# A change to a kernel

A Trainium2 kernel in raw Bass. Each change is traced through the code before it is run; then its result is given, and at the end why.

## The inputs

From the reference program:

~~~python
D_MODEL = 1024
BATCH = 1
SEQ = 1024
DEPTH = 2
POOL_WIDTH = 512
POOL_WINDOWS = (2, 4, 8, 16)
POOL_GROUP = POOL_WIDTH // len(POOL_WINDOWS)
CONV_WIDTH = 512
CONV_K = 3
AB_IN = 2 * POOL_WIDTH + 4 * CONV_WIDTH
AB_MIX = POOL_WIDTH + CONV_WIDTH
MLA_HEADS = 16
QK_NOPE = 64
QK_ROPE = 32
V_HEAD = 64
Q_LORA = 768
KV_LORA = 256
QK_HEAD = QK_NOPE + QK_ROPE
MLA_WIDTH = MLA_HEADS * V_HEAD
C_IN = Q_LORA + KV_LORA + QK_ROPE + MLA_WIDTH
ROPE_THETA = 10000.0
Q_BLOCK = 128
EPS = 1e-6
N_EVEN = (DEPTH + 1) // 2
N_ODD = DEPTH // 2
kernel_name = "hybrid_pool_shortconv_mla_trunk"
_drawn_inputs = setup_inputs
def setup_inputs(seed: int = 0) -> dict:
    key = jax.random.key(seed)
    ks = jax.random.split(key, 17)
    nrm = jax.random.normal
    f32 = jnp.float32
    x = nrm(ks[0], (BATCH, SEQ, D_MODEL), f32)
    offset = jax.random.randint(ks[1], (BATCH, 1), 0, 1024, dtype=jnp.int32)
    positions = (offset + jnp.arange(SEQ, dtype=jnp.int32)[None, :]).astype(jnp.int32)
    return {
        "x": x,
        "positions": positions,
        "norm_ab": 1.0 + 0.02 * nrm(ks[2], (N_EVEN, D_MODEL), f32),
        "w_in_ab": nrm(ks[3], (N_EVEN, D_MODEL, AB_IN), f32) * D_MODEL ** -0.5,
        "pool_w": nrm(ks[4], (N_EVEN, len(POOL_WINDOWS), POOL_GROUP, POOL_GROUP), f32) * POOL_GROUP ** -0.5,
        "pool_scale": 1.0 + 0.1 * nrm(ks[5], (N_EVEN, POOL_WIDTH), f32),
        "conv_w": nrm(ks[6], (N_EVEN, CONV_K, CONV_WIDTH), f32) * CONV_K ** -0.5,
        "w_out_ab": nrm(ks[7], (N_EVEN, AB_MIX, D_MODEL), f32) * AB_MIX ** -0.5,
        "norm_c": 1.0 + 0.02 * nrm(ks[8], (N_ODD, D_MODEL), f32),
        "w_in_c": nrm(ks[9], (N_ODD, D_MODEL, C_IN), f32) * D_MODEL ** -0.5,
        "q_lat_norm": 1.0 + 0.02 * nrm(ks[10], (N_ODD, Q_LORA), f32),
        "w_uq": nrm(ks[11], (N_ODD, Q_LORA, MLA_HEADS * QK_HEAD), f32) * Q_LORA ** -0.5,
        "kv_lat_norm": 1.0 + 0.02 * nrm(ks[12], (N_ODD, KV_LORA), f32),
        "w_ukv": nrm(ks[13], (N_ODD, KV_LORA, MLA_HEADS * (QK_NOPE + V_HEAD)), f32) * KV_LORA ** -0.5,
        "q_head_norm": 1.0 + 0.02 * nrm(ks[14], (N_ODD, QK_HEAD), f32),
        "k_head_norm": 1.0 + 0.02 * nrm(ks[15], (N_ODD, QK_HEAD), f32),
        "w_out_c": nrm(ks[16], (N_ODD, MLA_WIDTH, D_MODEL), f32) * MLA_WIDTH ** -0.5,
    }
def setup_inputs(seed=0):
    import zlib
    import numpy as np
    out = dict(_drawn_inputs(seed))
    spreads = {}
    factors = {'norm_ab': 3.122,
     'norm_c': 8.0,
     'q_lat_norm': 8.0,
     'kv_lat_norm': 8.0,
     'q_head_norm': 8.0,
     'k_head_norm': 8.0}
    for name, (base, spread) in spreads.items():
        noise = np.random.default_rng([zlib.crc32(name.encode()), seed]).standard_normal(out[name].shape)
        drawn = base * np.exp(spread * noise) if base else spread * noise
        out[name] = __import__('jax').numpy.asarray(drawn.astype(out[name].dtype))
    for name, factor in factors.items():
        out[name] = (out[name] * factor).astype(out[name].dtype)
    return out
~~~

## The kernel

This version passes the check below. Parts that the changes do not touch are left out, as marked.

~~~python
from contextlib import ExitStack
import concourse.bass as bass
import numpy as np
from concourse import mybir
F32 = mybir.dt.float32
F32R = mybir.dt.float32r
I32 = mybir.dt.int32
ACT = mybir.ActivationFunctionType
ALU = mybir.AluOpType
AX_X = mybir.AxisListType.X
P = 128
BANK = 512
S = 1024
D = 1024
NT = S // P
NK = D // P
# ... lines 17 to 21 left out
HEADS, NOPE, ROPE, VH = 16, 64, 32, 64
QKH = NOPE + ROPE
HALF = ROPE // 2
Q_LORA, KV_LORA = 768, 256
KQ, KKV = Q_LORA // P, KV_LORA // P
Q_COLS = HEADS * QKH
KV_COLS = HEADS * (NOPE + VH)
# ... lines 29 to 32 left out
SCALE = float(QKH) ** -0.5
MASKED = -1e30
PAIRS = HEADS // 2
# ... lines 36 to 41 stand in the diff
    def __call__(self, ins):
        self.n += 1
# ... lines 44 to 52 left out
def three_passes(nc, out, w_hi, w_lo, a_hi, a_lo, first, last):
    nc.tensor.matmul(out, w_hi, a_hi, start=first, stop=False)
    nc.tensor.matmul(out, w_hi, a_lo, start=False, stop=False)
    return nc.tensor.matmul(out, w_lo, a_hi, start=False, stop=last)
def phase(nc, name):
    ctx = ExitStack()
    def sb(n, shape, dt=F32):
        return ctx.enter_context(nc.sbuf_tensor(f"{name}_{n}", shape, dt))
    def ps(n, shape):
        return ctx.enter_context(nc.psum_tensor(f"{name}_{n}", shape, F32))
    def sem(n):
        return ctx.enter_context(nc.semaphore(f"{name}_{n}"))
    return ctx, sb, ps, sem
def constants(nc, ident, mask):
    ctx, sb, ps, sem = phase(nc, "const")
# ... lines 68 to 83 left out
def mixers(nc, x, gamma, w_in, pool_w, pool_scale, conv_w, ident, act_hi, act_lo, y, w_out, w_next, w_next_in):
    ctx, sb, ps, sem = phase(nc, "mix")
    with ctx:
        w = sb("w", [P, 2, NK, P])
        w_hi = sb("w_hi", [P, 2, NK, P], F32R)
        w_lo = sb("w_lo", [P, 2, NK, P], F32R)
# ... lines 90 to 111 left out
        proj = ps("proj", [P, 2, S])
# ... lines 113 to 118 left out
        turned, act_high, act_done = sem("turned"), sem("act_high"), sem("act_done")
        small = [sem(f"small{n}") for n in range(3)]
        hi_done, lo_done, proj_ready, evacuated = sem("hi_done"), sem("lo_done"), sem("proj_ready"), sem("evacuated")
# ... lines 122 to 124 left out
        dest = [u, za, hb, bb, cb, zb]
        w_rows = w_in.rearrange("(k p) n -> p k n", p=P)
        with nc.Block() as block:
            @block.sync
            def _(sp):
# ... lines 130 to 134 left out
                def load(m, j, col):
                    sp.wait_ge(lo_done, m + 1)
                    sp.dma_start(w[:, j % 2], w_rows[:, :, col]).then_inc(w_loaded[j % 2], 16)
                for j in range(2, 6):
                    load(j, j, slice(j * MIX, j * MIX + P))
                for k in range(NK):
                    sp.dma_start(w_next[:, k, :], w_out[k * P:(k + 1) * P, :]).then_inc(w_next_in[k], 16)
                with sp.Fori(1, GROUPS) as g:
                    for j in range(6):
                        load(6 * g + j, j, bass.ds(sp.snap(g * P + j * MIX), P))
            @block.gpsimd
# ... lines 146 to 151 stand in the diff
                def square(t):
                    act.wait_ge(x_in[t], 16)
                    if t:
                        act.wait_ge(squared, t)
                    nc.scalar.activation(squares[:], x_sb[:, t, :], ACT.Square,
                                         accum_out=ss[:, t:t + 1]).then_inc(squared, 1)
                def act_tile(t):
                    act.wait_ge(turned, t + 1)
                    nc.scalar.activation(act_hi[:, :, t * P:(t + 1) * P], tp[:, t % 2], ACT.Copy).then_inc(act_high, 1)
# ... lines 161 to 166 left out
                def high(m):
                    act.wait_ge(w_loaded[m % 2], 16 * (m // 2 + 1))
                    act.wait_ge(proj_ready, m + 1)
# ... lines 170 to 184 stand in the diff
                    if 1 <= m < N - 1:
                        high(m + 1)
# ... lines 187 to 189 left out
                    nc.scalar.activation(dest[m % 6][:], proj[:, m % 2], ACT.Silu if m % 6 in (1, 5) else ACT.Copy
                                         ).then_inc(evacuated, 1)
                    if m % 6 == 0:
                        nc.scalar.activation(pw_hi[:], pw[:, m // 6], ACT.Copy).then_inc(pw_high, 1)
            @block.vector
            def _(dve):
                link = Chain(dve, chain)
                def low(m):
                    dve.wait_ge(hi_done, m + 1)
                    nc.vector.tensor_tensor(w_lo[:, m % 2], w[:, m % 2], f32(w_hi[:, m % 2]),
                                            ALU.subtract).then_inc(lo_done, 1)
# ... lines 201 to 208 stand in the diff
                def norm(t):
                    nc.vector.scalar_tensor_tensor(xn[:, t % 2], x_sb[:, t, :], rstd[:, t:t + 1], gam[:],
                                                   ALU.mult, ALU.mult).then_inc(normed, 1)
                def act_low(t):
                    dve.wait_ge(act_high, t + 1)
# ... lines 214 to 232 stand in the diff
                def pool_sums(g):
                    win = WINDOWS[g]
                    src, n = u, 0
                    step = 1
                    while step < win:
                        dst = sums[:, n % 2]
                        link(nc.vector.tensor_tensor(dst[:, step:], src[:, step:], src[:, :S - step], ALU.add))
                        link(nc.vector.tensor_copy(dst[:, :step], src[:, :step]))
                        src, n, step = dst, n + 1, 2 * step
# ... lines 242 to 249 left out
                    nc.vector.tensor_tensor(d_lo[:], other, f32(d_hi[:]), ALU.subtract).then_inc(d_ready, 1)
# ... lines 251 to 279 left out
                def transpose(t):
                    pe.wait_ge(normed, t + 1)
                    pe.wait_ge(act_done, t + 1)
                    for k in range(NK):
                        last = nc.tensor.transpose(tp[:, t % 2, k], xn[:, t % 2, k * P:(k + 1) * P], ident[:])
                    last.then_inc(turned, 1)
# ... lines 286 to 324 left out
class Weights:
    def __init__(self, nc, keep, name):
        self.nc = nc
        self.w = keep.enter_context(nc.sbuf_tensor(f"{name}_w", [P, 2, NK, P], F32))
        self.w_hi = keep.enter_context(nc.sbuf_tensor(f"{name}_w_hi", [P, 2, NK, P], F32R))
        self.w_lo = keep.enter_context(nc.sbuf_tensor(f"{name}_w_lo", [P, 2, NK, P], F32R))
        self.w_loaded = [keep.enter_context(nc.semaphore(f"{name}_w_loaded{n}")) for n in range(2)]
        self.hi_done = keep.enter_context(nc.semaphore(f"{name}_hi_done"))
        self.lo_done = keep.enter_context(nc.semaphore(f"{name}_lo_done"))
    def load(self, sp, w_in, m, slot, col):
        sp.wait_ge(self.lo_done, m + 1)
        sp.dma_start(self.w[:, slot], w_in.rearrange("(k p) n -> p k n", p=P)[:, :, col]).then_inc(
            self.w_loaded[slot], 16)
    def high(self, act, m, proj_ready=None):
# ... lines 339 to 341 left out
        self.nc.scalar.activation(self.w_hi[:, m % 2], self.w[:, m % 2], ACT.Copy).then_inc(self.hi_done, 1)
    def low(self, dve, m):
        dve.wait_ge(self.hi_done, m + 1)
        self.nc.vector.tensor_tensor(self.w_lo[:, m % 2], self.w[:, m % 2], f32(self.w_hi[:, m % 2]),
                                     ALU.subtract).then_inc(self.lo_done, 1)
def output_projection(nc, name, features, res_dram, dest, w, w_hi, w_lo, w_in, norm=None, following=None):
    ctx, sb, ps, sem = phase(nc, name)
    with ctx:
        a_hi = sb("a_hi", [P, 2, NK, P], F32R)
# ... lines 351 to 357 stand in the diff
        stored = [sem(f"stored{n}") for n in range(SLOTS)]
        if norm:
            gamma, ident, act_hi, act_lo = norm
            gam = sb("gamma", [P, D])
# ... lines 362 to 370 left out
            turned, act_high, act_done = sem("turned"), sem("act_high"), sem("act_done")
        with nc.Block() as block:
            @block.sync
            def _(sp):
                def load(t):
                    n = t % SLOTS
                    sp.dma_start(res[:, n, :], res_dram[t * P:(t + 1) * P, :]).then_inc(res_in[n], 16)
# ... lines 378 to 395 left out
            def _(act):
                if norm:
                    act.dma_start(gam[:], gamma.to_broadcast([P, D])).then_inc(gamma_in, 16)
                def split_features(t):
                    act.wait_ge(projected, t + 1)
                    nc.scalar.activation(a_hi[:, t % 2], features[:, :, t * P:(t + 1) * P],
                                         ACT.Copy).then_inc(a_high, 1)
                split_features(0)
# ... lines 404 to 418 stand in the diff
                        following[1].high(act, t - 2)
            @block.vector
            def _(dve):
                dve.sem_inc(added, 2)
                if following:
                    dve.sem_inc(following[1].lo_done, 2)
                def low_features(t):
                    dve.wait_ge(a_high, t + 1)
                    nc.vector.tensor_tensor(a_lo[:, t % 2], features[:, :, t * P:(t + 1) * P],
                                            f32(a_hi[:, t % 2]), ALU.subtract).then_inc(a_done, 1)
                low_features(0)
                for k in range(NK):
# ... lines 431 to 443 stand in the diff
                    if norm:
                        one = slice(t, t + 1)
                        dve.wait_ge(squared, t + 1)
                        link(nc.vector.tensor_scalar(ms[:, one], ss[:, one], 1.0 / D, EPS, ALU.mult, ALU.add))
# ... lines 448 to 453 stand in the diff
                                                ALU.subtract).then_inc(act_done, 1)
                    if following and t in (2, 3):
                        following[1].low(dve, t - 2)
            @block.tensor
            def _(pe):
                def transpose(t):
                    pe.wait_ge(normed, t + 1)
                    if t:
                        pe.wait_ge(act_done, t)
                    for k in range(NK):
                        last = nc.tensor.transpose(tp[:, k], xn[:, k * P:(k + 1) * P], ident[:])
                    last.then_inc(turned, 1)
                pe.sem_inc(projected, 2)
                for t in range(NT):
                    pe.wait_ge(a_done, t + 1)
                    pe.wait_ge(added, t + 1)
                    for k in range(NK):
                        if t == 0:
                            pe.wait_ge(w_done, k + 1)
                        if norm and t and k == NK - 2:
                            transpose(t - 1)
                        for c in range(2):
                            cols = slice(c * BANK, (c + 1) * BANK)
# ... lines 477 to 486 stand in the diff
        gam = sb("gam", [P, KQ + KKV])
        squares = sb("squares", [P, S])
        sq = sb("sq", [P, 2, S])
        krt = sb("krt", [P, S])
# ... lines 491 to 501 left out
        kr = sb("kr", [P, NT, ROPE])
# ... lines 503 to 509 stand in the diff
        small_in = [sem(f"small_in{n}") for n in range(3)]
        proj_ready, evacuated = sem("proj_ready"), sem("evacuated")
# ... lines 512 to 514 left out
        LAT = KQ + KKV
        N = LAT + 1 + NK
        with nc.Block() as block:
            @block.sync
            def _(sp):
# ... lines 520 to 522 left out
                for k in range(KKV):
                    sp.dma_start(w_next[:, k, :], w_ukv[k * P:(k + 1) * P, :]).then_inc(w_next_in[k], 16)
# ... lines 525 to 529 left out
            def _(pool):
# ... lines 531 to 534 left out
                for n, m in enumerate([1, 2, 3, 4, 5, 7]):
                    if n:
                        pool.wait_ge(summed, n)
                    pool.wait_ge(squared, m + 1)
                    total = sq[:, 0 if m < KQ else 1, :]
# ... lines 540 to 552 stand in the diff
                act.wait_ge(gam_in[1], 16)
                for m in range(N):
                    if 1 <= m < N - 1:
                        weights.high(act, m + 1, proj_ready)
                    act.wait_ge(proj_ready, m + 3)
                    src = proj[:, m % 2]
                    if m < LAT:
# ... lines 560 to 567 left out
                        nc.scalar.activation(sq_dst, src, ACT.Square).then_inc(squared, 1)
# ... lines 569 to 575 left out
            def _(dve):
# ... lines 577 to 617 left out
                link(nc.vector.tensor_tensor(k_rope[:, :, :HALF], prod[:, 0], prod[:, 1], ALU.subtract))
                link(nc.vector.tensor_tensor(k_rope[:, :, HALF:], prod[:, 2], prod[:, 3], ALU.add))
                for m in range(LAT + 6, N):
# ... lines 621 to 637 stand in the diff
                    tile(LAT + j, j % 2)
                pe.wait_ge(ones_set, 1)
                pe.wait_ge(summed, LAT - 2)
# ... lines 641 to 655 left out
def _two_pi_parts():
# ... lines 657 to 659 left out
        parts.append(float(np.floor(rest / unit) * unit))
        rest -= parts[-1]
# ... lines 662 to 668 stand in the diff
        STEPS = 2 * NT
        def shared(name, like, blocks, dt):
            return nc.alloc_sbuf_tensor_at(name, [P, blocks, Q_COLS], dt, offset=like)
        at = -(-nc.sbuf_base // 32) * 32
# ... lines 673 to 678 left out
        RING = 4
# ... lines 680 to 701 left out
        projected, squared, v_done = sem("projected"), sem("squared"), sem("v_done")
# ... lines 703 to 708 stand in the diff
        half = KV_COLS // 2
# ... lines 710 to 730 left out
        def rms(n):
            return rms_qkv[:, 1 if n < NT else 0, n % NT:n % NT + 1]
        with nc.Block() as block:
            @block.sync
# ... lines 735 to 756 stand in the diff
                    if n >= 2:
# ... lines 758 to 766 stand in the diff
                    act.wait_ge(w_kv_in[k], 16)
                    for c in range(2):
                        cols = slice(c * half, (c + 1) * half)
                        nc.scalar.activation(w_kv_hi[:, k, cols], w_kv[:, k, cols], ACT.Copy).then_inc(kv_high, 1)
                for n in range(STEPS):
                    if n + 1 < STEPS:
                        split_features(n + 1)
                    if n == NT:
                        for k in range(EARLY, KQ):
                            act.wait_ge(uq_in[k], 16)
                            nc.scalar.activation(late_hi[:, k - EARLY, :], late[:, k - EARLY, :],
                                                 ACT.Copy).then_inc(uq_high, 1)
                    act.wait_ge(projected, n + 3)
# ... lines 780 to 785 left out
                    if n < NT:
                        if n >= 2:
                            act.wait_ge(v_stored[n % 2], 16 * (n // 2))
                        kv = out[:, n % 2].rearrange("p b c -> p (b c)").rearrange("p (h d) -> p h d", h=HEADS)
                        nc.scalar.activation(v[:, n % 2], kv[:, :, NOPE:], ACT.Copy, scale=rms(n)).then_inc(v_done, 1)
                        if n >= RING:
                            act.wait_ge(x_stored[n % RING], 16 * (n // RING))
                        nc.scalar.activation(x[:, n % RING, :, :NOPE], kv[:, :, :NOPE], ACT.Copy,
                                             scale=rms(n)).then_inc(k_done, 1)
# ... lines 795 to 800 stand in the diff
                def low_features(n):
                    dve.wait_ge(a_high, n + 1)
                    src, ks = features(n)
                    nc.vector.tensor_tensor(a_lo[:, n % 2, ks], src, f32(a_hi[:, n % 2, ks]),
                                            ALU.subtract).then_inc(a_done, 1)
                low_features(0)
                for k in range(KKV):
                    for c in range(2):
                        cols = slice(c * half, (c + 1) * half)
                        dve.wait_ge(kv_high, 2 * k + c + 1)
                        nc.vector.tensor_tensor(w_kv_lo[:, k, cols], w_kv[:, k, cols], f32(w_kv_hi[:, k, cols]),
                                                ALU.subtract).then_inc(kv_done, 1)
# ... lines 813 to 882 left out
            def _(pe):
# ... lines 884 to 906 left out
                with pe.Fori(NT // 2, NT) as i:
                    for e in range(2):
                        pe.wait_ge(k_done, NT + 1 + e)
                        pe.wait_ge(scaled, 2 * i + e - 1)
# ... lines 911 to 922 stand in the diff
        neg_max = sb("neg_max", [P, 2, NT])
        total = sb("total", [P, 2, NT])
        inv = sb("inv", [P, 2, NT])
        probs = [[sb(f"probs{c}{e}", [P, 4, (c + 1) * BANK]) for e in range(2)] for c in range(2)]
        pt_hi = sb("pt_hi", [P, 3, BANK], F32R)
        pt_lo = sb("pt_lo", [P, 3, BANK], F32R)
        o_part = sb("o_part", [P, BANK])
        carrier = sb("carrier", [P, 4])
        o_sum = sb("o_sum", [P, 2, BANK])
# ... lines 932 to 938 stand in the diff
        t_high = sem("t_high")
# ... lines 940 to 950 left out
        def is_head(h, n):
            return isinstance(h, int) and h == n
# ... lines 953 to 958 left out
        def slot(h, p):
# ... lines 960 to 971 left out
        def walk(w, Fori):
# ... lines 973 to 1001 left out
            def scores_0(h, e, pair, new_head=True):
# ... lines 1003 to 1006 left out
                w.product(h, e, 0, 0)
                w.turn(h, e, 0, 3)
# ... lines 1009 to 1017 stand in the diff
                    w.gating(h - 1, 1 - e, 1, pair)
# ... lines 1019 to 1055 left out
        class Idle:
# ... lines 1057 to 1059 left out
            def tile(self, h, e, p): pass
            def finish_tiles(self): pass
            def turn(self, h, e, c, j): pass
            def product(self, h, e, c, j): pass
            def output(self, h, e, c): pass
            def gating(self, h, e, c, pair): pass
        def block_cols(c, j):
            return slice(max(0, j - 4 * c) * P, BANK)
        with nc.Block() as block:
            @block.sync
            def _(sp):
# ... lines 1071 to 1083 stand in the diff
                    first = [sp.snap(pair * 2 * width) for _, _, width in parts]
                    sp.wait_ge(s_ready, 20 * pair - 14)
                    load(0, first[0])
                    load(1, first[1])
# ... lines 1088 to 1090 left out
            def _(pool):
# ... lines 1092 to 1098 left out
                    def tile(self, h, e, p):
                        if not is_head(h, 0):
                            pool.wait_ge(gated, 2 * h + (-1, -1, -1, 0, 0, 0, 1, 1)[p])
                        if p >= 2:
                            self.normalise(h, e, p - 2)
                        elif p == 0 and not is_head(h, 0):
                            self.normalise(h - 1, 1 - e, 6)
                            self.normalise(h - 1, 1 - e, 7)
# ... lines 1107 to 1124 left out
                pool.sem_inc(gated, 2)
                walk(Pool(), pool.Fori)
            @block.scalar
            def _(act):
                class Act(Idle):
                    def turn_part(self, n, which, sl, at, e):
                        for c in range(2):
# ... lines 1132 to 1136 left out
                            nc.scalar.activation(t_hi[e][which][0:QKH, cols], s_ps[0:QKH, sl, cols], ACT.Copy,
                                                 scale=1.0 if which else gqk[0:QKH, 1:2]).then_inc(t_high, 1)
                    def turn_q(self, h, e):
                        self.turn_part(2 * h, 0, slot_q(h), ring_q(h), e)
# ... lines 1141 to 1147 stand in the diff
                    def exponentials(self, h, e, p):
                        act.wait_ge(s_free, ring(h, p) + 3)
# ... lines 1150 to 1153 left out
                    def tile(self, h, e, p):
                        if p:
                            self.exponentials(h, e, p - 1)
                        elif not is_head(h, 0):
                            self.exponentials(h - 1, 1 - e, 7)
# ... lines 1159 to 1171 left out
            def _(dve):
                class Dve(Idle):
# ... lines 1174 to 1188 left out
                    def inverse(self, h, e, p, at=None):
# ... lines 1190 to 1192 left out
                        i = TILES[p]
# ... lines 1194 to 1199 stand in the diff
                            self.inverse(h - 1, 1 - e, 6, at)
                        else:
                            dve.wait_ge(s_ready, at + 1)
                            nc.vector.memset(carrier[:, 2 * e + p:2 * e + p + 1], 0.0)
                        i = TILES[p]
                        n = (i + 1) * P
                        nc.vector.tensor_tensor_reduce(probs[i // 4][e][:, i % 4, :n], scores(h, p, 0, n),
                                                       mask[:, S - n:], -SCALE, 3e38, ALU.add, ALU.min,
                                                       neg_max[:, e, i:i + 1]).then_inc(s_free, 1)
                        if p == 0 and not is_head(h, 0):
                            self.inverse(h - 1, 1 - e, 7)
# ... lines 1211 to 1213 left out
                    def turn(self, h, e, c, j):
                        n, cols = 4 * c + j, block_cols(c, j)
                        dve.wait_ge(pt_high, 12 * h + n + 1)
                        nc.vector.tensor_tensor(pt_lo[:, n % 3, cols], pt_ps[:, n % 3, cols],
                                                f32(pt_hi[:, n % 3, cols]), ALU.subtract).then_inc(pt_low, 1)
# ... lines 1219 to 1223 left out
                dve.sem_inc(s_free, 2)
                dve.sem_inc(pt_low, 3)
                dve.sem_inc(o_summed, 1)
                walk(Dve(), dve.Fori)
            @block.tensor
# ... lines 1229 to 1235 stand in the diff
                                                       stage[:, t, e * QKH:(e + 1) * QKH], ident[:])
                            if t == NT // 2 - 1:
# ... lines 1238 to 1243 left out
                    def tile(self, h, e, p):
                        if p == 0:
                            pe.wait_ge(s_free, ring_k(h) + 3)
                        pe.wait_ge(s_free, ring(h, p) + (-1 if alone(h, p) else 1))
                        q_hi, q_lo = t_hi[e][0], t_lo[e][0]
                        k_hi, k_lo = t_hi[e][1], t_lo[e][1]
                        i = TILES[p]
                        qs = slice(i * P, (i + 1) * P)
                        for kc in range(i // 4 + 1):
                            ks = slice(kc * BANK, min((kc + 1) * BANK, (i + 1) * P))
                            last = three_passes(nc, scores(h, p, ks.start, ks.stop), q_hi[0:QKH, qs], q_lo[0:QKH, qs],
                                                k_hi[0:QKH, ks], k_lo[0:QKH, ks], True, True)
                        last.then_inc(s_ready, 1)
# ... lines 1257 to 1265 left out
                    def product(self, h, e, c, j):
                        n, cols = 4 * c + j, block_cols(c, j)
                        pe.wait_ge(pt_low, 12 * h + n + 4)
                        if j == 0:
                            pe.wait_ge(v_low, h + 1)
                            pe.wait_ge(o_summed, 2 * h + c + 1)
                        nc.tensor.matmul(o_ps[:, cols], v2[e][:, j, :], pt_hi[:, n % 3, cols],
                                         start=(j == 0), stop=False)
                        nc.tensor.matmul(o_ps[:, cols], v2[e][:, j, :], pt_lo[:, n % 3, cols], start=False,
                                         stop=(j == 4 * c + 3)).then_inc(pv_done, 1)
                walk(Pe(), pe.Fori)
def a_pair(h, e):
    return (h - e + 2) // 2
def hybrid_trunk(nc, x, positions, norm_ab, w_in_ab, pool_w, pool_scale, conv_w, w_out_ab, norm_c, w_in_c,
                 q_lat_norm, w_uq, kv_lat_norm, w_ukv, q_head_norm, k_head_norm, w_out_c, out):
    x1_d = nc.dram_tensor("x1_scratch", [S, D], F32, kind="Internal").ap()
    q_d = nc.dram_tensor("q_scratch", [S, Q_COLS], F32, kind="Internal").ap()
    k_d = nc.dram_tensor("k_scratch", [S, Q_COLS], F32, kind="Internal").ap()
    v_d = nc.dram_tensor("v_scratch", [S, HEADS * VH], F32, kind="Internal").ap()
    with ExitStack() as keep:
        def sb(n, shape, dt=F32, ctx=keep):
            return ctx.enter_context(nc.sbuf_tensor(n, shape, dt))
        ident = sb("ident", [P, P])
        mask = sb("mask", [P, S])
        gqk = sb("gqk", [P, 2])
        rms_qkv = sb("rms_qkv", [P, 2, NT])
        k_rope_ss = sb("k_rope_ss", [P, NT])
        k_rope = sb("k_rope", [P, NT, ROPE])
        q_tab = sb("q_tab", [P, 4, NT, HALF])
        BIG = NK * S * 4
        base = -(-nc.sbuf_base // 32) * 32
        sb("arena01", [P, 2, NK, S])
        w_out0_in = [keep.enter_context(nc.semaphore(f"w_out0_in{k}")) for k in range(NK)]
# ... lines 1299 to 1305 stand in the diff
            sb("arena23", [P, 2, NK, S], F32, layers)
            w_out0, w_out0_lo = big(0, "w_out0"), big(0, "w_out0_lo", F32R)
            features, act1_lo = big(2, "features"), big(2, "act1_lo", F32R)
            act1_hi = big(3, "act1_hi", F32R)
# ... lines 1310 to 1317 stand in the diff
            w_kv = nc.alloc_sbuf_tensor_at("w_kv", [P, KKV, KV_COLS], F32, offset=w_kv_at)
# ... lines 1319 to 1329 stand in the diff
          "w_in_c", "q_lat_norm", "w_uq", "kv_lat_norm", "w_ukv", "q_head_norm", "k_head_norm", "w_out_c"]
# ... lines 1331 to 1343 left out
~~~

## The check

Each version is built for the chip and then run in the instruction-level simulator with its race detector on. The run must end, and the outputs must be finite and agree with the reference within bounds. A version can fail by a data race, a semaphore race, a deadlock, NaN or inf, wrong values, a read of memory that it has not written, or a refusal by the build. The simulator fills memory that was never written with NaN and refuses most reads of bytes that still belong to an earlier tile.

## Change 1, to the kernel above

~~~diff
--- before.py
+++ after.py
@@ -36,6 +36,8 @@
 TILES = (0, 1, 2, 3, 7, 6, 5, 4)
 def f32(ap):
     return ap.bitcast(F32)
+def by_tile(dram):
+    return dram.rearrange("(t p) c -> p t c", p=P)
 class Chain:
     def __init__(self, eng, sem, base=0):
         self.eng, self.sem, self.base, self.n = eng, sem, base, 0
@@ -146,6 +148,9 @@
             def _(pool):
                 nc.gpsimd.iota(count[:], pattern=[[1, max(WINDOWS)]], base=1, channel_multiplier=0,
                                allow_small_or_imprecise_dtypes=True).then_inc(counted, 1)
+                for m in range(2):
+                    pool.wait_ge(hi_done, m + 1)
+                    nc.gpsimd.tensor_tensor(w_lo[:, m], w[:, m], f32(w_hi[:, m]), ALU.subtract).then_inc(lo_done, 1)
             @block.scalar
             def _(act):
                 act.dma_start(gam[:], gamma.to_broadcast([P, D])).then_inc(gamma_in, 16)
@@ -170,15 +175,13 @@
                     nc.scalar.activation(w_hi[:, m % 2], w[:, m % 2], ACT.Copy).then_inc(hi_done, 1)
                 act.sem_inc(evacuated, 2)
                 high(0)
+                act_tile(0)
                 high(1)
-                square(4)
-                act_tile(0)
-                square(5)
-                act_tile(1)
-                square(6)
-                act_tile(2)
+                for t in range(1, 4):
+                    act_tile(t)
+                    square(t + 3)
                 square(7)
-                for t in range(3, NT):
+                for t in range(4, NT):
                     act_tile(t)
                 act.wait_ge(small[0], 16)
                 for m in range(N):
@@ -201,8 +204,8 @@
                 dve.sem_inc(lo_done, 2)
                 dve.sem_inc(mixed, 1)
                 dve.sem_inc(act_done, 2)
-                def statistics(half):
-                    ts = slice(half * NT // 2, (half + 1) * NT // 2)
+                def statistics(first, end):
+                    ts = slice(first, end)
                     dve.wait_ge(squared, ts.stop)
                     link(nc.vector.tensor_scalar(ms[:, ts], ss[:, ts], 1.0 / D, EPS, ALU.mult, ALU.add))
                     rsqrt(nc, link, rstd[:, ts], tmp[:, ts], ms[:, ts])
@@ -214,19 +217,20 @@
                     cols = slice(t * P, (t + 1) * P)
                     nc.vector.tensor_tensor(act_lo[:, :, cols], tp[:, t % 2], f32(act_hi[:, :, cols]),
                                             ALU.subtract).then_inc(act_done, 1)
-                statistics(0)
+                statistics(0, 2)
                 dve.wait_ge(gamma_in, 16)
                 norm(0)
                 norm(1)
-                low(0)
+                statistics(2, 4)
                 for t in range(NT):
-                    if t == 1:
-                        low(1)
                     act_low(t)
-                    if t == 2:
-                        statistics(1)
-                    if t + 2 < NT:
-                        norm(t + 2)
+                    if t == 3:
+                        statistics(4, NT)
+                        norm(4)
+                    if t >= 3 or t < 2:
+                        nxt = t + 2
+                        if nxt < NT:
+                            norm(nxt)
                 dve.wait_ge(counted, 1)
                 dve.wait_ge(small[1], 16)
                 dve.wait_ge(small[2], 16)
@@ -351,7 +355,7 @@
         a_lo = sb("a_lo", [P, 2, NK, P], F32R)
         SLOTS = 3
         res = sb("res", [P, SLOTS, D])
-        out = ps("out", [P, 2, D])
+        out = following[2] if following else ps("out", [P, 2, D])
         res_in = [sem(f"res_in{n}") for n in range(SLOTS)]
         w_high, w_done, a_high, a_done = sem("w_high"), sem("w_done"), sem("a_high"), sem("a_done")
         projected, added = sem("projected"), sem("added")
@@ -404,15 +408,17 @@
                 for k in range(NK):
                     act.wait_ge(w_in[k], 16)
                     nc.scalar.activation(w_hi[:, k, :], w[:, k, :], ACT.Copy).then_inc(w_high, 1)
+                split_features(1)
                 for t in range(NT):
-                    if t + 1 < NT:
-                        split_features(t + 1)
                     if norm:
                         act.wait_ge(added, t + 3)
                         if t:
                             act.wait_ge(squared, t)
                         nc.scalar.activation(squares[:], res[:, t % SLOTS, :], ACT.Square,
                                              accum_out=ss[:, t:t + 1]).then_inc(squared, 1)
+                    if t + 2 < NT:
+                        split_features(t + 2)
+                    if norm:
                         act.wait_ge(turned, t + 1)
                         nc.scalar.activation(act_hi[:, :, t * P:(t + 1) * P], tp[:], ACT.Copy).then_inc(act_high, 1)
                     if following and t in (2, 3):
@@ -431,13 +437,12 @@
                     dve.wait_ge(w_high, k + 1)
                     nc.vector.tensor_tensor(w_lo[:, k, :], w[:, k, :], f32(w_hi[:, k, :]),
                                             ALU.subtract).then_inc(w_done, 1)
+                low_features(1)
                 if norm:
                     link = Chain(dve, scalars)
                     dve.wait_ge(gamma_in, 16)
                 for t in range(NT):
                     n = t % SLOTS
-                    if t + 1 < NT:
-                        low_features(t + 1)
                     dve.wait_ge(res_in[n], 16 * (t // SLOTS + 1))
                     dve.wait_ge(projected, t + 3)
                     nc.vector.tensor_tensor(res[:, n, :], out[:, t % 2, :], res[:, n, :], ALU.add).then_inc(added, 1)
@@ -448,6 +453,9 @@
                         rsqrt(nc, link, rstd[:, one], tmp[:, one], ms[:, one])
                         nc.vector.scalar_tensor_tensor(xn[:], res[:, n, :], rstd[:, one], gam[:],
                                                        ALU.mult, ALU.mult).then_inc(normed, 1)
+                    if t + 2 < NT:
+                        low_features(t + 2)
+                    if norm:
                         dve.wait_ge(act_high, t + 1)
                         cols = slice(t * P, (t + 1) * P)
                         nc.vector.tensor_tensor(act_lo[:, :, cols], tp[:], f32(act_hi[:, :, cols]),
@@ -477,10 +485,19 @@
                             last = three_passes(nc, out[:, t % 2, cols], a_hi[:, t % 2, k], a_lo[:, t % 2, k],
                                                 w_hi[:, k, cols], w_lo[:, k, cols], k == 0, k == NK - 1)
                     last.then_inc(projected, 1)
-                if norm:
-                    transpose(NT - 1)
+                if following:
+                    early, ps_next = following[1], following[2]
+                    pe.wait_ge(act_done, NT // 2)
+                    for m in range(2):
+                        pe.wait_ge(early.lo_done, m + 3)
+                        pe.wait_ge(added, NT + 1 + m)
+                        for k in range(NK):
+                            if m and k == 3:
+                                transpose(NT - 1)
+                            three_passes(nc, ps_next[:, m, :BANK], early.w_hi[:, m, k], early.w_lo[:, m, k],
+                                         act_hi[:, k, :BANK], act_lo[:, k, :BANK], k == 0, k == NK - 1)
 def latent_projection(nc, w_in, positions, q_lat_g, kv_lat_g, q_head_g, k_head_g, ident, act_hi, act_lo,
-                      latent, gate, rms_qkv, q_tab, k_rope, k_rope_ss, weights, w_ukv, w_next, w_next_in):
+                      latent, gate, rms_qkv, q_tab, k_rope, k_rope_ss, weights, proj, w_ukv, w_next, w_next_in):
     ctx, sb, ps, sem = phase(nc, "lat")
     with ctx:
         w_hi, w_lo, lo_done = weights.w_hi, weights.w_lo, weights.lo_done
@@ -503,7 +520,6 @@
         ktab = sb("ktab", [P, 4, NT, HALF])
         prod = sb("prod", [P, 4, NT, HALF])
         kr2 = sb("kr2", [P, NT, ROPE])
-        proj = ps("proj", [P, 2, S])
         small_ps = ps("small", [P, BANK])
         turned_ps = ps("turned", [P, NT, ROPE])
         gam_in = [sem("gam_in0"), sem("gam_in1")]
@@ -540,13 +556,13 @@
                     nc.gpsimd.tensor_tensor(total, total, squares[:], ALU.add).then_inc(summed, 1)
             @block.scalar
             def _(act):
+                act.sem_inc(evacuated, 2)
                 with nc.allow_non_contiguous_dma(reason="a few scalars per channel or token"):
                     act.dma_start(gam[:, :KQ], q_lat_g.rearrange("(k p) -> p k", p=P)).then_inc(gam_in[0], 16)
                     act.dma_start(gam[:, KQ:], kv_lat_g.rearrange("(k p) -> p k", p=P)).then_inc(gam_in[1], 16)
                     act.dma_start(pos_i[:], positions.rearrange("(t p) -> p t", p=P)).then_inc(small_in[0], 16)
                 act.dma_start(head_g[:, 0], q_head_g[:, NOPE:].to_broadcast([P, ROPE])).then_inc(small_in[1], 16)
                 act.dma_start(head_g[:, 1], k_head_g[:, NOPE:].to_broadcast([P, ROPE])).then_inc(small_in[2], 16)
-                act.sem_inc(evacuated, 2)
                 act.wait_ge(reduced, 2)
                 nc.scalar.activation(trig[:], red[:], ACT.Sin).then_inc(trig_done, 1)
                 act.wait_ge(gam_in[0], 16)
@@ -621,17 +637,19 @@
                     weights.low(dve, m)
             @block.tensor
             def _(pe):
-                def tile(m, slot):
+                def tile(m, slot, chunks=range(2)):
                     pe.wait_ge(lo_done, m + 3)
                     pe.wait_ge(evacuated, m + 1)
-                    for c in range(2):
+                    for c in chunks:
                         for k in range(NK):
                             cols = slice(c * BANK, (c + 1) * BANK)
                             last = three_passes(nc, proj[:, slot, cols], w_hi[:, slot, k], w_lo[:, slot, k],
                                                 act_hi[:, k, cols], act_lo[:, k, cols], k == 0, k == NK - 1)
                     last.then_inc(proj_ready, 1)
                 pe.sem_inc(proj_ready, 2)
-                with pe.Fori(0, LAT // 2) as i:
+                for m in range(2):
+                    tile(m, m, (1,))
+                with pe.Fori(1, LAT // 2) as i:
                     for e in range(2):
                         tile(2 * i + e, e)
                 for j in range(3):
@@ -662,7 +680,7 @@
     return parts + [float(np.float32(rest))]
 TWO_PI = _two_pi_parts()
 def head_projections(nc, w_kv, w_kv_lo, w_kv_at, w_kv_in, w_uq, latent, rms_qkv, q_tab, k_rope, k_rope_ss,
-                     q_head_g, k_head_g, gqk, q_d, k_d, v_d, q_stored):
+                     q_head_g, k_head_g, gqk, q_d, k_d, v_d, q_stored, stages, loaded):
     ctx, sb, ps, sem = phase(nc, "heads")
     with ctx:
         EARLY = KQ - 2
@@ -703,6 +721,7 @@
         k_done = sem("k_done")
         chain, reduced, scaled = sem("chain"), sem("reduced"), sem("scaled")
         turned, multiplied, half_read = sem("turned"), sem("multiplied"), sem("half_read")
+        q_first, q_copied = sem("q_first"), sem("q_copied")
         x_stored = [sem(f"x_stored{e}") for e in range(RING)]
         g_in, g_made = [sem("g_in0"), sem("g_in1")], sem("g_made")
         v_stored = [sem(f"v_stored{e}") for e in range(2)]
@@ -735,22 +754,32 @@
             def _(sp):
                 for k in range(EARLY):
                     sp.dma_start(uq[:, k, :], w_uq[k * P:(k + 1) * P, :]).then_inc(uq_in[k], 16)
+                with nc.allow_non_contiguous_dma(reason="a few scalars per channel"):
+                    sp.dma_start(gqk[0:QKH, 0:1], q_head_g.rearrange("a d -> d a")).then_inc(g_in[0], 16)
+                    sp.dma_start(gqk[0:QKH, 1:2], k_head_g.rearrange("a d -> d a")).then_inc(g_in[1], 16)
                 for n in range(STEPS):
                     t, e = n % NT, n % 2
+                    if n == STEPS - 1:
+                        for slot in range(RING):
+                            sp.wait_ge(x_stored[slot], 16 * len(range(slot, STEPS - 1, RING)))
+                        for slot in range(2):
+                            sp.wait_ge(v_stored[slot], 16 * (NT // 2))
+                        sp.wait_ge(projected, STEPS + 2)
+                        k_st, q_st, v_st = (stages[name] for name in "kqv")
+                        sp.dma_start(k_st[:], by_tile(k_d)[:, :, :2 * QKH]).then_inc(loaded["k"], 16)
+                        sp.dma_start(q_st[:, :NT - 1], by_tile(q_d)[:, :NT - 1, :2 * QKH]).then_inc(q_first, 16)
+                        sp.dma_start(v_st[:], by_tile(v_d)[:, :, :2 * VH]).then_inc(loaded["v"], 16)
                     sp.wait_ge(turned, n + 1 + (n == STEPS - 1))
                     dest, flat = k_d if n < NT else q_d, x[:, n % RING].rearrange("p h d -> p (h d)")
                     if n == STEPS - 1:
-                        for part, done in ((slice(0, 2 * QKH), q_stored[0]), (slice(2 * QKH, Q_COLS), q_stored[1])):
-                            sp.dma_start(dest[t * P:(t + 1) * P, part], flat[:, part]).then_inc(done, 16)
+                        sp.dma_start(dest[t * P:(t + 1) * P, :], flat).then_inc(q_stored, 16)
                         continue
                     sp.dma_start(dest[t * P:(t + 1) * P, :], flat).then_inc(x_stored[n % RING], 16)
                     if n < NT:
                         sp.dma_start(v_d[t * P:(t + 1) * P, :],
                                      v[:, e].rearrange("p h d -> p (h d)")).then_inc(v_stored[e], 16)
-                for e in range(RING):
-                    sp.wait_ge(x_stored[e], 16 * len(range(e, STEPS - 1, RING)))
-                for e in range(2):
-                    sp.wait_ge(v_stored[e], 16 * (NT // 2))
+                sp.wait_ge(q_first, 16)
+                sp.sem_inc(loaded["q"], 16)
             @block.scalar
             def _(act):
                 def split_features(n):
@@ -758,9 +787,6 @@
                         act.wait_ge(projected, n + 1)
                     src, ks = features(n)
                     nc.scalar.activation(a_hi[:, n % 2, ks], src, ACT.Copy).then_inc(a_high, 1)
-                with nc.allow_non_contiguous_dma(reason="a few scalars per channel"):
-                    act.dma_start(gqk[0:QKH, 0:1], q_head_g.rearrange("a d -> d a")).then_inc(g_in[0], 16)
-                    act.dma_start(gqk[0:QKH, 1:2], k_head_g.rearrange("a d -> d a")).then_inc(g_in[1], 16)
                 act.sem_inc(k_done, 2)
                 split_features(0)
                 for k in range(KKV):
@@ -795,6 +821,10 @@
                     if 1 <= n <= EARLY:
                         act.wait_ge(uq_in[n - 1], 16)
                         nc.scalar.activation(uq_hi[:, n - 1, :], uq[:, n - 1, :], ACT.Copy).then_inc(uq_high, 1)
+                act.wait_ge(turned, STEPS + 1)
+                nc.scalar.activation(stages["q"][:, NT - 1], x[:, (STEPS - 1) % RING, :2].rearrange("p h d -> p (h d)"),
+                                     ACT.Copy).then_inc(q_copied, 1)
+                act.wait_ge(q_copied, 1)
             @block.vector
             def _(dve):
                 link = Chain(dve, chain)
@@ -911,12 +941,11 @@
                         step(2 * i + e, e, KQ, 3, uq_ready,
                              lambda k, cc: uq_hi[:, k, cc] if k < EARLY else late_hi[:, k - EARLY, cc],
                              lambda k, cc: uq_lo[:, k, cc] if k < EARLY else late_lo[:, k - EARLY, cc])
-def attention(nc, q_d, k_d, v_d, q_stored, gqk, ident, mask, gate, w_out, w_next, w_next_in):
+def attention(nc, q_d, k_d, v_d, q_stored, gqk, stages, loaded, ident, mask, gate, w_out, w_next, w_next_in):
     ctx, sb, ps, sem = phase(nc, "att")
     with ctx:
-        q_st = sb("q_st", [P, NT, 2 * QKH])
-        k_st = sb("k_st", [P, NT, 2 * QKH])
-        v_st = sb("v_st", [P, NT, 2 * VH])
+        sb("stages_place", [P, NT, 2 * (QKH + QKH + VH)])
+        q_st, k_st, v_st = (stages[name] for name in "qkv")
         t_hi = [[sb(f"{n}t_hi{e}", [P, S], F32R) for n in "qk"] for e in range(2)]
         t_lo = [[sb(f"{n}t_lo{e}", [P, S], F32R) for n in "qk"] for e in range(2)]
         v2 = [sb(f"v2{e}", [P, NT, 2 * VH], F32R) for e in range(2)]
@@ -932,7 +961,6 @@
         s_ps = ps("s_ps", [P, 2, S])
         pt_ps = ps("pt_ps", [P, 3, BANK])
         o_ps = ps("o_ps", [P, BANK])
-        loaded = [sem(f"loaded_{n}") for n in "qkv"]
         s_ready = sem("s_ready")
         s_free = sem("s_free")
         half_ready = sem("half_ready")
@@ -1009,9 +1037,9 @@
                 w.product(h, e, 0, 1)
                 w.tile(h + 1, 1 - e, 1)
                 w.product(h, e, 0, 2)
-                w.product(h, e, 0, 3)
                 if new_head:
                     w.turn_k(h + 2, e)
+                w.product(h, e, 0, 3)
                 w.output(h, e, 0)
                 w.tile(h + 1, 1 - e, 2)
                 if not is_head(h, 0):
@@ -1071,13 +1099,9 @@
                 parts = ((q_st, q_d, QKH), (k_st, k_d, QKH), (v_st, v_d, VH))
                 def load(n, first):
                     dst, src, width = parts[n]
-                    view = src.rearrange("(t p) c -> p t c", p=P)
-                    sp.dma_start(dst[:], view[:, :, bass.ds(first, 2 * width)]).then_inc(loaded[n], 16)
-                load(1, 0)
-                sp.wait_ge(q_stored[0], 16)
-                load(0, 0)
-                load(2, 0)
-                sp.wait_ge(q_stored[1], 16)
+                    view = by_tile(src)
+                    sp.dma_start(dst[:], view[:, :, bass.ds(first, 2 * width)]).then_inc(loaded["qkv"[n]], 16)
+                sp.wait_ge(q_stored, 16)
                 for k in range(NK):
                     sp.dma_start(w_next[:, k, :], w_out[k * P:(k + 1) * P, :]).then_inc(w_next_in[k], 16)
                 with sp.Fori(1, PAIRS) as pair:
@@ -1141,7 +1165,7 @@
                     def turn_k(self, h, e):
                         self.turn_part(2 * h + 1, 1, 1, ring_k(h), e)
                     def split_v(self, h, e):
-                        act.wait_ge(loaded[2], a_pair(h, e) * 16)
+                        act.wait_ge(loaded["v"], a_pair(h, e) * 16)
                         if not (is_head(h, 0) or is_head(h, 1)):
                             act.wait_ge(pv_done, 12 * h - 12)
                         nc.scalar.activation(v2[e][:, :, rows(e)], v_st[:, :, rows(e)], ACT.Copy).then_inc(v_high, 1)
@@ -1194,6 +1218,8 @@
                         nc.vector.reciprocal(inv[:, e, i:i + 1], total[:, e, i:i + 1]).then_inc(inv_done, 1)
                     def tile(self, h, e, p):
                         at = ring(h, p)
+                        if is_head(h, 0) and p == 4:
+                            dve.wait_ge(q_stored, 16)
                         if p >= 2:
                             self.inverse(h, e, p - 2, at)
                         elif p == 0 and not is_head(h, 0):
@@ -1229,7 +1255,7 @@
             def _(pe):
                 class Pe(Idle):
                     def transposes(self, n, stage, at, sl, h, e):
-                        pe.wait_ge(loaded[n], a_pair(h, e) * 16)
+                        pe.wait_ge(loaded["qk"[n]], a_pair(h, e) * 16)
                         pe.wait_ge(s_free, at + 1)
                         for t in range(NT):
                             last = nc.tensor.transpose(s_ps[0:QKH, sl, t * P:(t + 1) * P],
@@ -1299,7 +1325,8 @@
         w_out1_in = [keep.enter_context(nc.semaphore(f"w_out1_in{k}")) for k in range(NK)]
         def big(n, name, dt=F32):
             return nc.alloc_sbuf_tensor_at(name, [P, NK, S], dt, offset=base + n * BIG)
-        q_stored = [keep.enter_context(nc.semaphore(f"q_stored{n}")) for n in range(2)]
+        q_stored = keep.enter_context(nc.semaphore("q_stored"))
+        loaded = {name: keep.enter_context(nc.semaphore(f"loaded_{name}")) for name in "qkv"}
         w_kv_in = [keep.enter_context(nc.semaphore(f"w_kv_in{k}")) for k in range(KKV)]
         constants(nc, ident, mask)
         with ExitStack() as layers:
@@ -1310,8 +1337,9 @@
             mixers(nc, x[0], norm_ab, w_in_ab[0], pool_w[0], pool_scale[0], conv_w[0], ident,
                    big(1, "act0_hi", F32R), big(3, "act0_lo", F32R), features, w_out_ab[0], w_out0, w_out0_in)
             lat_weights = Weights(nc, layers, "lat")
+            lat_ps = layers.enter_context(nc.psum_tensor("lat_proj", [P, 2, S], F32))
             output_projection(nc, "out0", features, x[0], x1_d, w_out0, big(1, "w_out0_hi", F32R), w_out0_lo,
-                              w_out0_in, (norm_c, ident, act1_hi, act1_lo), (w_in_c[0], lat_weights))
+                              w_out0_in, (norm_c, ident, act1_hi, act1_lo), (w_in_c[0], lat_weights, lat_ps))
             latent, gate = big(1, "latent"), big(0, "gate")
             w_kv_at = -(-nc.sbuf_base // 32) * 32
             sb("kv_place_early", [P, KKV, KV_COLS], F32, layers)
@@ -1319,11 +1347,14 @@
             w_kv_lo = nc.alloc_sbuf_tensor_at("w_kv_lo", [P, KKV, KV_COLS], F32R, offset=w_kv_at)
             latent_projection(nc, w_in_c[0], positions[0], q_lat_norm[0], kv_lat_norm[0], q_head_norm,
                               k_head_norm, ident, act1_hi, act1_lo, latent, gate, rms_qkv, q_tab, k_rope,
-                              k_rope_ss, lat_weights, w_ukv[0], w_kv, w_kv_in)
+                              k_rope_ss, lat_weights, lat_ps, w_ukv[0], w_kv, w_kv_in)
+        st_at = -(-nc.sbuf_base // 32) * 32
+        stages = {name: nc.alloc_sbuf_tensor_at(f"{name}_st", [P, NT, 2 * w], F32, offset=st_at + n * NT * 2 * QKH * 4)
+                  for n, (name, w) in enumerate((("q", QKH), ("k", QKH), ("v", VH)))}
         head_projections(nc, w_kv, w_kv_lo, w_kv_at, w_kv_in, w_uq[0], latent, rms_qkv, q_tab, k_rope, k_rope_ss,
-                         q_head_norm, k_head_norm, gqk, q_d, k_d, v_d, q_stored)
+                         q_head_norm, k_head_norm, gqk, q_d, k_d, v_d, q_stored, stages, loaded)
         w_out1 = big(1, "w_out1")
-        attention(nc, q_d, k_d, v_d, q_stored, gqk, ident, mask, gate, w_out_c[0], w_out1, w_out1_in)
+        attention(nc, q_d, k_d, v_d, q_stored, gqk, stages, loaded, ident, mask, gate, w_out_c[0], w_out1, w_out1_in)
         with nc.sbuf_tensor("w_out1_hi", [P, NK, D], F32R) as w_hi:
             output_projection(nc, "out1", gate, x1_d, out[0], w_out1, w_hi, big(1, "w_out1_lo", F32R), w_out1_in)
 INPUTS = ["x", "positions", "norm_ab", "w_in_ab", "pool_w", "pool_scale", "conv_w", "w_out_ab", "norm_c",
~~~

### Trace

1. Hunks in order.
 - `by_tile` helper: a DRAM view.
 - mixers, Pool: writes `w_lo[:, 0]` and `w_lo[:, 1]`, increments `lo_done` twice.
 - mixers, Activation: order of `act_tile` and `square`.
 - mixers, Vector: `statistics(first, end)`, three ranges; `low(0)` and `low(1)` removed.
 - output_projection: `out` becomes `following[2]`; features split two tiles ahead; PE computes bank 0 of two latent tiles.
 - latent_projection: `proj` passed in, `evacuated` pre-increment moved, PE does chunk 1 for m = 0, 1.
 - head_projections: `gqk` DMAs on SP, early stage loads, one `q_stored`, `q_first`, `q_copied`.
 - attention: stages placed by offset, `loaded` a dict, `turn_k` before `product(...,3)`, Vector waits `q_stored` at p == 4.
 - hybrid_trunk: `lat_ps`, `stages`, `loaded`.

2. mixers, Activation and Vector order. Vector: statistics(0,2), norm 0, 1, statistics(2,4), act_low 0, norm 2, act_low 1, norm 3, act_low 2, act_low 3, statistics(4,8), norm 4, norm 5, act_low 4, norm 6, act_low 5, norm 7. Does any norm overwrite an `xn` slot too early? norm(4) (slot 0) follows act_low(2), which waits `act_high` 3, after transpose 2. norm(5) follows act_low(3), norm(7) act_low(5). statistics(4,8) waits `squared` 8; Activation issues square(7) after act_tile(3), which needs only norm(3). No cycle; closed.

3. mixers, Pool. Is the operand legal? Inputs and output are SBUF, `ALU.subtract`; GpSimd is barred from PSUM. `w_hi[:, m]` is written before `hi_done` m+1. Closed for legality.

4. mixers, `lo_done` values. Vector does `dve.sem_inc(lo_done, 2)`; Pool adds one for m = 0 and one for m = 1; Vector's `low(m)` adds later ones. SP `load(2)` waits 3: Pool's two give only 2, so Vector's +2 and Pool's first are both needed unless `low(2)` helps, and `low(2)` needs `load(2)`. So 3 means tile 0.

5. `load(3)` waits 4, meant as "Pool finished m = 1". Which sums reach 4? Either 2 + Pool 0 + Pool 1, or 2 + Pool 0 + Vector `low(2)`. Is `low(2)` ordered after Pool's m = 1? `low(2)` waits `hi_done` 3, incremented by `high(2)`. `high(2)` waits `w_loaded[0]` 32 (from `load(2)`, needing 3) and `proj_ready` 3. Under the m + 1 spacing, that is tile 0 finished, which needs at least `lo_done` 3. On the printed lines none of these names Pool's second subtract; Pool's `hi_done` 2 wait only orders its start. Formerly both increments came from Vector in program order, which made the count unambiguous.

6. What hangs on it? `load(3)` writes `w[:, 1]`, which Pool's m = 1 subtract reads, and PE's tile 1 reads `w_lo[:, 1]`, which Pool writes. The PE lines of mixers and the Vector loop calling `low(2)` are left out; no printed line supplies an edge from Pool's m = 1. In likely timing Pool finishes long before, so values would be right. On the printed lines the ambiguity between increments of two engines remains.

7. output_projection. ACT at t: square, split_features(t+2) waiting tile t projected, then `turned` t+1. transpose(t) comes in PE's tile t+1, needing `a_done` t+2. Vector issues low_features(t+1) in trip t-1, before waiting `act_high` t. No cycle. a_lo slot t%2 is overwritten after `projected` t+3, which is tile t. Closed.

8. Early tiles on PE: m = 0 waits `added` 9 = 2 + tiles 0..6, so slot 0 has been read; m = 1 waits 10. `early.lo_done` 3 and 4 come from t = 2 and 3. `act_done` 4 covers tokens 0..511, equal to `:BANK`. transpose(7) inside m = 1 writes `tp`, other banks, and needs `normed` 8, already possible after `added` 10. Closed.

9. Latent tail: tile(0) and tile(1) compute chunk 1 only, banks 1 and 3, starting with k == 0. The first matmul's clearing touches one 2 KiB bank, as the Trainium skill's PSUM page says, so chunk 0 stays. Fori runs 1..3 over tiles 2..7. `lat_ps` uses 4 banks, `tp` 2. Closed.

10. Stages: q at 0, k at 6144, v at 12288, ending 16384; `stages_place` is 8·512·4 = 16384. The overlay on the heads' buffers is written after `projected` 18 (all 16 steps) and, for row 7 of q, after `turned` 17. Which heads buffer lies there is left out. The k load follows `x_stored` 64, 64, 64, 48 for the slots; q rows 0..6 were stored at n = 8..14. Row 7 comes from `x[:, 3, :2]`, 192 columns. `loaded["q"]` gets 16 after `q_first`; later pairs add 16 by DMA. The Trainium skill's DMA page asks that a DMA semaphore be 0 at first DMA use; here it is 16 by then, yet the counts match `a_pair * 16`. No failure is shown by a printed line.

11. Attention: the last q store still reads `x` slot 3 when attention begins. The Vector wait at p == 4 stands before the first write of `probs[1]`; the place of `x` is left out. SP waits `q_stored` before later q loads. Moving `product(...,3)` behind `turn_k` is done for all engines through `walk`, and `turn(h, e, 0, 3)` comes before both. No cycle seen.

12. Weighing: the arithmetic and waits elsewhere hold on the printed lines. The strongest suspicion is `lo_done`, now raised by Pool and Vector without an edge between Pool's m = 1 and Vector's m = 2, so that value 4 can be met by either. It lies early in the run. The forecast is a semaphore race, with doubt left by the unprinted lines and by how strictly the detector treats two incrementing engines.

Verdict before the run: it fails with a semaphore race (chance of passing: 42 in 100).

### Result

The version passed the check.

## Why change 1 passed

A near version failed with a data race:

~~~text
RaceCondition: Single-core race (core 0)
WRITE(att_probs10) without proper synchronization with prior op READ(heads_x) that updates q_stored to 16, but this WRITE only waited on q_stored >= 0. The prior op is SDMA packets on HWDGE queue of SP (qSPDynamicHW) engines 0,1,2,3,4,5,6,7,8,9,10,11,12,13,14,15 (#107 on engine 0).
Prior Instruction I-3273 :  SP DMACopy wait:S[heads_turned]>=17 out=[dt.float32@q_scratch_set+1376256:[[1536, 128], [1, 1536]]] in=[dt.float32@heads_x_set+4608:[[6144, 128], [1, 1536]]] queue=qSPDynamicHW mode=Copy oob_is_err=True cce_op=AluOpType.bypass single_packet=False ant_dge_precooked=True  update:S[q_stored]+=16
[cut]
~~~

From that version to this one:

~~~diff
--- before.py
+++ after.py
@@ -1219,4 +1219,6 @@
                     def tile(self, h, e, p):
                         at = ring(h, p)
+                        if is_head(h, 0) and p == 4:
+                            dve.wait_ge(q_stored, 16)
                         if p >= 2:
                             self.inverse(h, e, p - 2, at)
~~~

The easiest place to break is the last q store. `sp.dma_start(dest[t * P:(t + 1) * P, :], flat).then_inc(q_stored, 16)` is left in flight when head_projections ends, and it still reads `x` slot 3 (offset 4608 = 3 · 1536). Attention then reuses those bytes.

With `TILES = (0, 1, 2, 3, 7, 6, 5, 4)`, head 0 writes `probs[0][0]` for p 0 to 3. At p == 4, i is 7, so Vector first writes `probs[1][0]`, the `att_probs10` of the message. `dve.wait_ge(q_stored, 16)` stands before that write.

The near version lacks only this wait. Its run reports WRITE(att_probs10) against READ(heads_x), with `q_stored >= 0` waited on. The deciding rule comes from the message: where no other wait covers the read, a compute write into bytes that an SP store reads needs the store's full increment of 16. The DMA page agrees that only 16 means everything has landed.

In the old kernel the q load was issued on SP after both store parts. The load's completion therefore likely covered their reads of `x`, since within one ring a later packet's write comes after an earlier packet's read, if the packets used the same rings (not run). The change issues the first loads before the last store, so that cover is gone.

For the first pair, row 7 of q does not come from that store: `stages["q"][:, NT - 1]` is copied from `x` on Activation.

The trace in hindsight. Step 12 went wrong. It took the missing printed edge between Pool's m = 1 subtract and Vector's `low(2)`, which steps 5 and 6 rightly noted, as a semaphore race on `load(3)`'s wait for 4. The assumption was that there was a count of `lo_done` that either of two engines could complete. The run reported none, so the passing version does not have it as far as the checker sees; what orders `low(2)`'s increment after that wait, or after Pool's second increment, is not shown, and the pass settles nothing for the chip.

Printed code makes Pool early: `high(1)` stands right after `act_tile(0)`, while `high(2)` follows every remaining `act_tile` and needs `load(2)` and `proj_ready`. That is distance, not proof.

Step 11 met the deciding line, "The Vector wait at p == 4 stands before the first write of `probs[1]`", but left the overlap open. It did not ask why that wait had become necessary: SP's loads had moved ahead of the store. Step 10 gave the source of q row 7 without naming `q_copied`.

To carry over. When a change moves loads ahead of a store that is still in flight at the end of a phase, find the first write into the store's source bytes in the next phase and check that its engine waits, directly or through another engine that has waited, on the store's own full count, or on that of a later DMA whose writes follow the store's reads on every ring the store uses.
